# A change to a kernel

A Trainium2 kernel in raw Bass. Each change is traced through the code before it is run; then its result is given, and at the end why.

## The inputs

From the reference program:

~~~python
D_MODEL = 1024
BATCH = 1
SEQ = 1024
DEPTH = 1
DEC_BATCH = 8
DEC_SEQ = 1
PAST_LEN = 4096
PAGE_SIZE = 128
ATTN_WIDTH = D_MODEL // 2
POOL_WIDTH = D_MODEL - ATTN_WIDTH
N_HEADS = 8
HEAD_DIM = ATTN_WIDTH // N_HEADS
POOL_WINDOWS = (2, 4, 8, 16)
N_POOL_GROUPS = len(POOL_WINDOWS)
POOL_GROUP_DIM = POOL_WIDTH // N_POOL_GROUPS
POOL_STATE_LEN = max(POOL_WINDOWS) - 1
D_FF = -(-8 * D_MODEL // 768) * 256
IN_COLS = 3 * ATTN_WIDTH + N_HEADS + POOL_WIDTH
QBLOCK = 128
DEEPNORM_ALPHA = (2.0 * DEPTH) ** 0.25
DEEPNORM_BETA = (8.0 * DEPTH) ** -0.25
LN_EPS = 1e-5
NEG_INF = -1e30
kernel_name = "hymba_fox_poolformer_deepnorm_step"
~~~

The reference program's inputs, by name, type and shape:

~~~text
x_prompt: float32 [1, 1024, 1024]
x_sample: float32 [8, 1, 1024]
cache_k: float32 [1, 320, 128, 8, 64]
cache_v: float32 [1, 320, 128, 8, 64]
cache_logf: float32 [1, 320, 128, 8]
state_pool: float32 [1, 8, 15, 512]
page_table: int32 [8, 32]
w_in: float32 [1, 1024, 2056]
b_f: float32 [1, 8]
w_pool: float32 [1, 4, 128, 128]
pool_scale: float32 [1, 512]
w_o: float32 [1, 1024, 1024]
ln1_g: float32 [1, 1024]
ln1_b: float32 [1, 1024]
w_gate: float32 [1, 1024, 2816]
w_up: float32 [1, 1024, 2816]
w_down: float32 [1, 2816, 1024]
ln2_g: float32 [1, 1024]
ln2_b: float32 [1, 1024]
~~~

## The kernel

This version passes the check below. Parts that the changes do not touch are left out, as marked.

~~~python
from contextlib import ExitStack
import numpy as np
import concourse.bass as bass
from concourse import mybir
F32 = mybir.dt.float32
F32R = mybir.dt.float32r
I32 = mybir.dt.int32
U32 = mybir.dt.uint32
ALU = mybir.AluOpType
ACT = mybir.ActivationFunctionType
AX = mybir.AxisListType
P = 128
D = 1024
KC = D // P
ROWS = 1024
RT = ROWS // P
# ... lines 17 to 20 left out
PAIRS = H // 2
STEPS = 2 * RT
GROUPS = 4
STATE = 15
NPAGE = 32
CH = 4
NCH = NPAGE // CH
# ... lines 28 to 34 stand in the diff
DFF = 2816
FT = DFF // P
SCALE = HD ** -0.5
# ... lines 38 to 42 left out
WS = 3
# ... lines 44 to 51 left out
SLOTS = PAIRS * STEPS
def product_steps():
    share = [RT + 4 - s % RT for s in range(STEPS) for _ in range(2)]
# ... lines 55 to 150 left out
def numbered(names):
    return {name: n for n, name in enumerate(names)}
def build(nc, t):
    ctx = ExitStack()
    with ctx:
        def sb(name, shape, dt=F32):
            return ctx.enter_context(nc.sbuf_tensor(name, shape, dt))
        def sem(name):
# ... lines 159 to 168 stand in the diff
        AR = sb("AR", [P, 10 * D + 16])
        ident = sb("ident_sb", [P, P])
# ... lines 171 to 207 left out
        PSM = ctx.enter_context(nc.psum_tensor("PSM", [P, 8, HALF], F32))
# ... lines 209 to 219 left out
        def output_weights(m):
            if m == 2:
                lo = [WH[:, 2, :], WL[:, 2, :]]
                hi = [R2[:, 4, :], R2[:, 5, :]]
            else:
                part = (WH, WL) if m in (0, 3) else (R2, R2)
                at = 2 * (m in (1, 4))
                hi = [part[0][:, r, :] for r in range(2)]
                lo = [part[1][:, at + r, :] for r in range(2)]
            return [[x.rearrange("p (k n) -> p k n", n=OCW) for x in part] for part in (hi, lo)]
        def output_load(i, c):
            return 4 if c == 0 and i >= HRT else c
        def raw_weight(e):
            return (e + 2) % WS
        def weight_slot(kind, f):
            if kind == "D":
                return (WH[:, 2, :], WL[:, 2, :]) if f % 2 == 0 else (R2[:, 4, :], R2[:, 5, :])
# ... lines 237 to 240 left out
        TB = PSM[:, 4:6, :].rearrange("p a n -> p (a n)")
# ... lines 242 to 244 left out
        sc = SC[:].rearrange("p t h -> p (t h)")
        xs_raw, wf_raw = sc[:, 2 * KC * NB:3 * KC * NB], sc[:, 3 * KC * NB:]
# ... lines 247 to 260 stand in the diff
        LF, LS = ACC[:, 0:2, :], ACC[:, 2:4, :]
        GT = ACC[:, 0:2, :]
# ... lines 263 to 269 stand in the diff
        UN = WR[0:STATE, 2, AW:D]
        PROD = WR[32:32 + NB, 2, AW:D]
        XR = AR[:, 4 * D:8 * D].rearrange("p (i n) -> p i n", i=HRT)
        WP = QB[:].rearrange("p (g n) -> p g n", g=GROUPS)
        STT = WR[0:NB * STATE, 2, 0:AW]
# ... lines 275 to 282 left out
        HOME = [ACC[:, 7, :], ACC[:, 1, :], ACC[:, 2, :], ACC[:, 3, :]]
        def raw_product(n, m):
            kind, p = n % 3, n // 3
            dst = ACC[:, TILES[n] - 3 * PAIRS + GROUPS, :] if n >= 3 * PAIRS else (QX, KX[p % 2], VST)[kind]
# ... lines 287 to 296 left out
        LG2, LB2 = WR[:, 0, :], WR[:, 1, :]
# ... lines 298 to 306 left out
        def slots():
            return [(x, *divmod(x, STEPS)) for x in range(SLOTS + 2)]
        order, torder = ["F"], ["F", ("kn", 0)]
        for x, p, s in slots():
            order += [("s", x)] if x < SLOTS else []
            torder += [("g", x - 4)] if x in (4, 5) else []
            torder += [("vn", p)] if s == 1 and p < PAIRS else []
            torder += [("kn", p + 1)] if s == 11 and p + 1 < PAIRS else []
            torder += [("t", x - 1)] if 1 <= x <= SLOTS else []
# ... lines 316 to 322 stand in the diff
        def raw_slot(e):
            return e % WS if e < KC + 2 * WS else 0
# ... lines 325 to 328 left out
        xswf_ld, small_ld, raw_ld = sem("xswf_ld"), sem("small_ld"), [sem(f"raw_ld{n}") for n in range(WS)]
# ... lines 330 to 334 left out
        tb_full, tb_free = sem("tb_full"), sem("tb_free")
        ob_full, ob_free = sem("ob_full"), sem("ob_free")
# ... lines 337 to 341 left out
        suf_scan, conv_hi, conv_lo = sem("suf_scan"), sem("conv_hi"), sem("conv_lo")
        kn_st, vn_st, e_done, inv_done = sem("kn_st"), sem("vn_st"), sem("e_done"), sem("inv_done")
        pt_hi, vn_kept, home_done = sem("pt_hi"), sem("vn_kept"), sem("home_done")
# ... lines 345 to 352 left out
        ffn_ld = [sem(f"ffn_ld{n}") for n in range(WS)]
# ... lines 354 to 358 left out
        ke_ld = [sem(f"ke_ld{n}") for n in range(KE)]
        qw_ld = [sem("qw_ld0"), sem("qw_ld1")]
        qw_used, q_st, sc_st, sc_ld = (sem(n) for n in ("qw_used", "q_st", "sc_st", "sc_ld"))
        v_ld = [sem("v_ld0"), sem("v_ld1")]
        k_mul, k_red, v_used, bank6_zero = sem("k_mul"), sem("k_red"), sem("v_used"), sem("bank6_zero")
# ... lines 364 to 374 left out
        def _(sp):
# ... lines 376 to 384 left out
            def entry(e):
                if e >= WS:
                    before = max(n for n in range(e) if raw_slot(n) == raw_slot(e))
                    sp.wait_ge(ent_lo, before + 1)
                if e == 1 or e > KC:
                    src = t["w_in"][TILES[0 if e == 1 else e - KC]]
                else:
                    src = t["xT"][:, max(0, e - 1), :]
                sp.dma_start(WR[:, raw_slot(e), :], src).then_inc(raw_ld[raw_slot(e)], 16)
# ... lines 394 to 404 left out
            def query_weights(p):
                if p == 0:
                    sp.wait_ge(ent_lo, KC + WS + 1)
                elif p == 1:
                    sp.wait_ge(ent_lo, KC + 2 * WS)
                elif p == 2:
# ... lines 411 to 417 stand in the diff
                else:
                    pages(n, KE_SLOTS, n, t["cache_k"], ke_ld)
            def early_scores(b):
                sp.wait_ge(k_red, NKP * (b + 1))
# ... lines 422 to 426 left out
            for e in range(WS, KC + 2 * WS):
# ... lines 428 to 432 left out
            entry(KC + 2 * WS)
# ... lines 434 to 437 left out
            query_weights(2)
            query_weights(3)
# ... lines 440 to 451 stand in the diff
                    if ENTRY[n - 1] + 2 == x:
                        entry(KC + n)
# ... lines 454 to 459 left out
                for n in range(KE, EARLY):
                    if ERED[n - KE] == x:
                        if n % NKP == 0:
                            queries(n // NKP)
                        early_keys(n)
                        if n % NKP == KE - 1:
                            early_scores(n // NKP - 1)
                if x == ERED[-1] + 1:
                    early_scores(NE - 1)
                    sp.wait_ge(k_mul, EARLY)
                    sp.dma_start(WP, t["w_pool"]).then_inc(mix_ld, 16)
            def output_load_raw(m):
                if m >= 1:
                    sp.wait_ge(wo_lo, m)
                sp.dma_start(WR[:, 0:2, :].rearrange("p a n -> p (a n)"), t["w_o4"][OCHUNK[m]]).then_inc(wo_ld, 16)
            def keys(n):
                if n >= KS:
                    pages(EARLY + n, KR, n % KS, t["cache_k"], k_ld, k_red, EARLY + n - KS + 1)
                else:
                    pages(EARLY + n, KR, n, t["cache_k"], k_ld)
            def weight_tile(e):
                kind, f, _ = WORDER[e]
                if e >= WS:
                    sp.wait_ge(ffn_lo, e - WS + 1)
# ... lines 484 to 489 stand in the diff
            sp.wait_ge(s_free, U["s", SLOTS - 1] + 1)
            for i in range(HRT):
                if i == 2:
                    sp.wait_ge(ob_full, O["pv", SLOTS - 1] + 1)
                sp.dma_start(XR[:, i, :], t["x"][i * P:(i + 1) * P, :]).then_inc(xr_ld, 16)
            sp.wait_ge(ob_full, O["pv", SLOTS - 1] + 1)
            output_load_raw(2)
            sp.wait_ge(sn_st, 16 * 3)
            sp.wait_ge(ob_free, O["sw"] + 1)
            sp.wait_ge(tb_free, T["un"] + 1)
# ... lines 500 to 510 left out
            for i in range(HRT, RT):
                sp.dma_start(ACC[:, i, :], t["x"][i * P:(i + 1) * P, :]).then_inc(x_ld, 16)
# ... lines 513 to 527 left out
            def stream_tile(n):
                if n < 2:
                    sp.wait_ge(k_red, NB * NKP)
# ... lines 531 to 589 left out
            def store_half(i, half):
                hc = slice(half * HALF, (half + 1) * HALF)
                sp.dma_start(t["y_p"][i * P:(i + 1) * P, hc], ACC[:, i, hc]).then_inc(y_st, 16)
            for i in range(RT - 2):
                sp.wait_ge(n2_b, i + 1)
                sp.dma_start(t["y_p"][i * P:(i + 1) * P, :], ACC[:, i, :]).then_inc(y_st, 16)
# ... lines 596 to 606 left out
            sp.wait_ge(kn_st, 16 * PAIRS)
            sp.wait_ge(vn_st, 16 * PAIRS)
        @block.gpsimd
        def _(pool):
# ... lines 611 to 626 left out
            pool.wait_ge(ob_free, O["ft"] + 1)
            pool.dma_start(t["f_p"].rearrange("(i p) h -> p i h", p=P), f_rows).then_inc(misc_st, 16)
            pool.dma_start(t["f_s"], f_new[:]).then_inc(misc_st, 16)
            def multiply(n):
                b, c = divmod(n, NKP)
                if n < EARLY:
                    pool.wait_ge(ke_ld[n % KE], 16 * KP * (n // KE + 1))
# ... lines 634 to 643 left out
            def entry_rest(n):
# ... lines 645 to 648 left out
                pool.tensor_tensor(lo, WR[:, raw_slot(e), :], hi.bitcast(F32), ALU.subtract).then_inc(ent_lo, 1)
            for x, p, s in slots():
                if x == 6:
                    pool.wait_ge(tb_free, T["g", 1] + 1)
                    for b in range(NB):
                        pool.dma_start(G_d[b], GT[:, b // 4, (b % 4) * NPAGE * H:(b % 4 + 1) * NPAGE * H]).then_inc(g_st, 16)
                if s == 2 and 1 <= p < PAIRS - 1:
                    pool.wait_ge(conv_lo, 6 * p + 6)
                if s == 14 and p + 1 < PAIRS - 1:
                    pool.wait_ge(conv_lo, 6 * (p + 1) + 3)
                for n in range(2 * WS, NWT):
                    if ENTRY[n] + 1 == x:
                        entry_rest(n)
                for n in range(EARLY):
                    if EMUL[n] == x:
                        multiply(n)
            pool.wait_ge(kn_st, 16 * PAIRS)
            pool.wait_ge(tb_free, T["vn", PAIRS - 1] + 1)
            for at in WIN_AT:
                pool.memset(AR[:, at - 8:at], 0.0).then_inc(pads, 1)
            pool.wait_ge(pads, 2)
            for g in reversed(range(GROUPS)):
# ... lines 671 to 674 left out
                u = ACC[:, GROUPS + g, :]
# ... lines 676 to 685 left out
            pool.wait_ge(tb_free, T["un"] + 1)
            pool.dma_start(t["p_p"], UN).then_inc(misc_st, 16)
            pool.wait_ge(tb_free, T["sn", 1] + 1)
# ... lines 689 to 692 left out
            def rest(e):
# ... lines 694 to 696 left out
                pool.tensor_tensor(lo, WR[:, raw_weight(e), :], hi.bitcast(F32), ALU.subtract).then_inc(ffn_lo, 1)
# ... lines 698 to 710 left out
            for i in range(RT - 1):
# ... lines 712 to 715 left out
                pool.tensor_tensor(ACC[:, i, cols], ACC[:, i, cols], LB2[:, cols], ALU.add).then_inc(n2_b, 1)
        @block.scalar
        def _(act):
            def entry_hi(e):
                act.wait_ge(raw_ld[raw_slot(e)], raw_count(e))
                if e == 1 or e > KC:
                    n = 0 if e == 1 else e - KC
                    if n >= WS:
                        act.wait_ge(pt_full, 3 * (n - WS) + 3)
# ... lines 725 to 727 left out
                act.copy(dst, WR[:, raw_slot(e), :]).then_inc(ent_hi, 1)
            def keep(n, m):
# ... lines 730 to 732 left out
                elif 3 <= n < 3 * PAIRS:
                    kind, p = n % 3, n // 3
                    if kind == 0:
# ... lines 736 to 753 stand in the diff
                    act.copy(SST[:, TILES[n], :], third(n, m)[:, LASTW:])
                    act.copy(raw_product(n, m), third(n, m)[:, 0:LASTW]).then_inc(pt_free, 1)
            def query_hi(p, hh):
                a = slice(64 * hh, 64 * hh + 64)
                act.wait_ge(pt_free, 9 * p + 3)
                if p >= 1:
                    act.wait_ge(s_full, U["s", STEPS * (p - 1) + RT * hh + RT - 1] + 1)
                act.copy(R2[a, 3 * hh, :], QX[a, :]).then_inc(conv_hi, 1)
            def key_hi(p, hh, n):
                a, b = slice(64 * hh, 64 * hh + 64), slice(64 - 64 * hh, 128 - 64 * hh)
                act.wait_ge(pt_free, 9 * p + 6)
                if p >= 1:
                    act.wait_ge(s_full, U["s", STEPS * (p - 1) + RT * hh + RT - 1] + 1)
                act.copy(R2[(a, b)[n], 3 * hh + 1, :], KX[p % 2][a, :]).then_inc(conv_hi, 1)
            def store_rows(kind, p):
                if kind == "kn":
                    act.wait_ge(tb_free, T["kn", p] + 1)
                else:
                    act.wait_ge(vn_kept, p + 1)
                src, dst, stored = (KN, t["k_p"], kn_st) if kind == "kn" else (VN, t["v_p"], vn_st)
                act.dma_start(dst[:, p * P:(p + 1) * P].rearrange("(i q) n -> q i n", q=P),
                              src.rearrange("q (i n) -> q i n", i=RT)).then_inc(stored, 16)
# ... lines 776 to 789 stand in the diff
                act.wait_ge(ob_free, O["pv", STEPS * p + STEPS - 1] + 1)
                act.wait_ge(g_st, 16 * NB)
                act.copy(ACC[:, p, :], HOME[p]).then_inc(home_done, 1)
            def output_hi(m):
                act.wait_ge(wo_ld, 16 * (m + 1))
                if m == 0:
                    act.wait_ge(pt_full, 3 * (NWT - 1))
# ... lines 797 to 802 stand in the diff
                act.copy(hi, WR[:, 0:2, :]).then_inc(wo_hi, 1)
            def cat_rows_hi(half, k):
# ... lines 805 to 807 left out
                elif k < PAIRS:
                    act.wait_ge(ob_free, O["pv", STEPS * k + STEPS - 1] + 1)
# ... lines 810 to 812 left out
                act.copy(XH[:, k, hc], ACC[:, k, hc]).then_inc(cat_hi, 1)
            act.wait_ge(xswf_ld, 32)
            act.copy(XH[:, :, ROWS:], xs_raw.rearrange("p (k n) -> p k n", k=KC)).then_inc(small_hi, 1)
            act.copy(wfH[:].rearrange("p k n -> p (k n)"), wf_raw).then_inc(small_hi, 1)
            entry_hi(0)
            act.wait_ge(ent_hi, 2)
            for e in range(2, KC + WS):
                entry_hi(e)
            act.wait_ge(small_ld, 16 * 9)
            act.copy(identR[:], ident[:]).then_inc(cons_hi, 1)
            act.copy(causalR[:], causal).then_inc(cons_hi, 1)
# ... lines 824 to 837 left out
            entry_hi(KC + WS)
# ... lines 839 to 841 left out
            entry_hi(KC + WS + 1)
            entry_hi(KC + WS + 2)
            for x, p, s in slots():
                if x < SLOTS:
                    w = (x % RT + 1) * P
                    act.wait_ge(s_free, U["s", x] + 1)
                    act.activation(L[x % 2][:, 0:w], L[x % 2][:, 0:w], ACT.Exp, scale=-1.0,
                                   bias=negm[:, x % 2:x % 2 + 1], accum_out=rsum[:, x % 2:x % 2 + 1]
                                   ).then_inc(e_done, 1)
                if s == 1 and p < PAIRS:
                    value_rows(p)
                if s == 2 and p == 1:
                    keep_home(p - 1)
                if s == 3 and p < PAIRS:
                    store_rows("vn", p)
                if s == 11 and p + 1 < PAIRS:
                    key_rows(p + 1)
                if x < SLOTS:
                    for n, m, k in CHUNKS[p, 2 * s]:
                        if k == KC - 1:
                            keep(n, m)
                v = x - 1
# ... lines 864 to 872 stand in the diff
                            keep(n, m)
                if s == 10 and p + 1 < PAIRS:
# ... lines 875 to 882 left out
                for n in range(2 * WS, NWT):
                    if ENTRY[n] == x:
                        entry_hi(KC + n)
                if x == SLOTS - 3:
# ... lines 887 to 893 left out
            def tile_hi(e):
                kind, f, _ = WORDER[e]
                act.wait_ge(ffn_ld[raw_weight(e)], 16 * (e // WS + 1))
# ... lines 897 to 906 left out
                act.copy(weight_slot(kind, f)[0], WR[:, raw_weight(e), :]).then_inc(ffn_hi, 1)
# ... lines 908 to 910 left out
            def rows_hi(v):
                act.wait_ge(tb_full, T["x1", v] + 1)
                act.copy(XH[:, :, v * P:(v + 1) * P], TB.rearrange("p (k n) -> p k n", k=KC)).then_inc(x1_hi, 1)
            def rows_alpha(v):
                act.wait_ge(x1_hi, v + 1)
                act.mul(ACC[:, v, :], ACC[:, v, :], ALPHA).then_inc(n1_alpha, 1)
# ... lines 917 to 933 left out
            def hidden_hi(f):
                if f == FT - 1:
                    for half, ready, count, done in ((0, gu_half, 1, hh_half), (1, gu_done, FT, hh_done)):
                        hc = slice(half * HALF, (half + 1) * HALF)
                        act.wait_ge(ready, count)
                        act.copy(R2[:, 2, hc], GU[:, hc]).then_inc(done, 1)
                    return
                act.wait_ge(gu_done, f + 1)
                act.copy(R2[:, 2 * (f % 2), :], GU).then_inc(hh_done, 1)
# ... lines 943 to 946 left out
            def factors():
                act.wait_ge(ln2_ld, 32)
                act.wait_ge(silu_done, FT)
                act.copy(GB2, LG2).then_inc(n2_f, 1)
                act.wait_ge(e_var, 2)
                act.copy(BB2, LB2).then_inc(n2_lb, 1)
            def normalize(i):
                if i < RT:
# ... lines 955 to 958 left out
                    act.activation(GU, ACC[:, i, :], ACT.Square, bias=mv[:, i, 1:2], accum_out=sd[:, i, 1:2]).then_inc(n2_sq, 1)
                    act.wait_ge(n2_sq, i + 1)
                    act.activation(sd[:, i, 0:1], sd[:, i, 1:2], ACT.Sqrt, scale=1.0 / D, bias=eps[:]).then_inc(n2_sd, 1)
                if 1 <= i < RT:
# ... lines 963 to 965 left out
                    act.activation(ACC[:, v, :], ACC[:, v, :], ACT.Copy, scale=rs[:, v, 0:1]).then_inc(n2_y, 1)
# ... lines 967 to 969 left out
            def sample_partials(g):
# ... lines 971 to 976 left out
                act.copy(gu_s[:, 0:n], PSM[:, 7, 0:n]).then_inc(e_gs, 1)
# ... lines 978 to 1017 left out
        def _(pe):
# ... lines 1019 to 1022 left out
            def claim_tb(n):
                if n >= 1:
                    pe.wait_ge(tb_free, n)
# ... lines 1026 to 1052 left out
            for k in range(KC):
# ... lines 1054 to 1059 left out
                for at, (a, b) in enumerate(((0, 0), (1, 0), (0, 1))):
# ... lines 1061 to 1063 left out
                    for m in range(3):
                        ins = pe.matmul(fbank[m], w[a][:, k, :], x[b][:, k, m * TH:(m + 1) * TH],
                                        start=(k == 0 and at == 0), stop=(k == KC - 1 and at == 2))
                        if k == KC - 1 and at == 2 and m >= 1:
                            ins.then_inc((s_full, tb_full)[m - 1], 1)
# ... lines 1069 to 1077 left out
            pe.transpose(ob[0:NB, RT * H:(RT + 1) * H], fz[:, ROWS:FRW], ident[0:H, 0:H]).then_inc(ob_full, 1)
            claim_tb(T["kn", 0])
            pe.wait_ge(pt_free, 6)
            turn(lambda i: KX[0][:, i * P:(i + 1) * P]).then_inc(tb_full, 1)
            pe.wait_ge(cons_hi, 2)
            def scores(x, p, s):
                hh, i = s // RT, s % RT
                if i == 0:
                    pe.wait_ge(conv_hi, 6 * p + 3 * hh + 3)
                    pe.wait_ge(conv_lo, 6 * p + 3 * hh + 3)
                ps, w = claim(U["s", x]), (i + 1) * P
                for c in range(0, w, HALF):
                    n = min(HALF, w - c)
                    diag = c + n == w
                    for part in (1, 2):
                        ins = pe.matmul(ps[:, c:c + n], R2[:, 3 * hh, i * P:(i + 1) * P],
                                        R2[:, 3 * hh + part, c:c + n], start=(part == 1),
                                        stop=(part == 2 and not diag))
# ... lines 1096 to 1098 left out
            def weighted_values(v):
                p, at = divmod(v, STEPS)
                hh, i = at // RT, at % RT
                claim_ob(O["pv", v])
                pe.wait_ge(inv_done, v + 1)
                pe.transpose(OB[0:HD, 2 * P:3 * P], rinv[:, i, hh:hh + 1].to_broadcast([P, HD]), ident[:])
                pe.wait_ge(tb_free, T["t", v] + 1)
# ... lines 1106 to 1112 stand in the diff
                ps, at = claim(U["w", g]), window(g)
                pe.wait_ge(mix_ld, 16 * 3)
                for half in range(2):
# ... lines 1116 to 1119 left out
            def sample_queries(m):
                ob = claim_ob(O["q", m])
                for p in (2 * m, 2 * m + 1):
# ... lines 1123 to 1135 stand in the diff
                    pe.wait_ge(suf_scan, 2)
                    ob = claim_ob(O["c"])
                    for m in range(2):
                        ins = pe.matmul(ob[:, m * H:(m + 1) * H], cum, suftot[:, m, :], start=True, stop=True)
                    ins.then_inc(ob_full, 1)
                if x in (4, 5):
                    pe.wait_ge(ob_free, O["c"] + 1)
                    claim_tb(T["g", x - 4])
                    turn(lambda h: LS[:, x - 4, h * P:(h + 1) * P]).then_inc(tb_full, 1)
                if s == 1 and p < PAIRS:
                    claim_tb(T["vn", p])
                    pe.wait_ge(pt_free, 9 * p + 9)
                    turn(lambda i: VST[:, i * P:(i + 1) * P]).then_inc(tb_full, 1)
                if s == 11 and p + 1 < PAIRS:
                    claim_tb(T["kn", p + 1])
                    pe.wait_ge(pt_free, 9 * p + 15)
                    turn(lambda i: KX[(p + 1) % 2][:, i * P:(i + 1) * P]).then_inc(tb_full, 1)
                if x < SLOTS:
# ... lines 1154 to 1156 left out
                if 0 <= v < SLOTS:
                    claim_tb(T["t", v])
                    pe.wait_ge(e_done, v + 1)
                    turn(lambda i: L[v % 2][:, i * P:(i + 1) * P], n=v % RT + 1).then_inc(tb_full, 1)
                if x in MIXSLOT:
                    mixer(MIXSLOT[x])
# ... lines 1163 to 1168 stand in the diff
                for j in range(8):
                    ins = pe.transpose(TB[0:NB, j * P:(j + 1) * P], SST[:, 8 * m + j, :], ident[:])
                ins.then_inc(tb_full, 1)
            turn_sample(0)
            turn_sample(1)
            ob = claim_ob(O["sp"])
# ... lines 1175 to 1177 left out
            ins.then_inc(ob_full, 1)
            claim_tb(T["un"])
            pe.wait_ge(u_tail, GROUPS)
            for g in range(GROUPS):
                ins = pe.transpose(TB[0:STATE, g * P:(g + 1) * P], UT[:, g, 0:STATE], ident[:])
            ins.then_inc(tb_full, 1)
            mixer(0)
            def sample_mixer():
                ob = claim_ob(O["sw"])
# ... lines 1187 to 1189 left out
                ins.then_inc(ob_full, 1)
            def rows_turn(v):
                claim_tb(T["x1", v])
                pe.wait_ge(n1_b, v + 1)
                turn(lambda k: ACC[:, v, k * P:(k + 1) * P]).then_inc(tb_full, 1)
# ... lines 1195 to 1226 left out
            def first_unit(u):
# ... lines 1228 to 1231 left out
                if n == 0:
                    pe.wait_ge(tb_free, T["x1", HRT * (half + 1) - 1] + 1)
# ... lines 1234 to 1404 left out
        def _(dve):
            link = Chain(dve, dve_chain)
            def entry_lo(e):
# ... lines 1408 to 1413 left out
                dve.tensor_tensor(lo, WR[:, raw_slot(e), :], hi.bitcast(F32), ALU.subtract).then_inc(ent_lo, 1)
            def query_lo(p, hh):
                a, b = slice(64 * hh, 64 * hh + 64), slice(64 - 64 * hh, 128 - 64 * hh)
                dve.wait_ge(conv_hi, 6 * p + 3 * hh + 1)
                dve.tensor_tensor(R2[b, 3 * hh, :], QX[a, :], R2[a, 3 * hh, :].bitcast(F32), ALU.subtract
                                  ).then_inc(conv_lo, 1)
            def key_lo(p, hh, n):
                a, b = slice(64 * hh, 64 * hh + 64), slice(64 - 64 * hh, 128 - 64 * hh)
                dve.wait_ge(conv_hi, 6 * p + 3 * hh + 2)
                dve.tensor_tensor(R2[(a, b)[n], 3 * hh + 2, :], KX[p % 2][a, :], R2[a, 3 * hh + 1, :].bitcast(F32),
                                  ALU.subtract).then_inc(conv_lo, 1)
            def reduce_keys(n):
# ... lines 1426 to 1437 left out
                dve.tensor_reduce(out[:, c * KP:(c + 1) * KP, :].rearrange("p j h -> p (j h)"),
                                  keys.rearrange("p (a n) -> p a n", n=HD), AX.X, ALU.add).then_inc(k_red, 1)
            def mixer_input(g):
# ... lines 1441 to 1446 left out
                dve.scalar_tensor_tensor(out=win[:, 16:], in0=win[:, 16:], scalar=0.5 ** (g + 1), in1=u[:, 16:],
                                         op0=ALU.mult, op1=ALU.subtract).then_inc(d_done, 1)
            def mixer_output(g):
                dve.wait_ge(s_full, U["w", g] + 1)
                dve.wait_ge(u_tail, GROUPS - g)
                dve.tensor_scalar(ACC[:, GROUPS + g, :], S, psc[:, g:g + 1], None, ALU.mult).then_inc(s_free, 1)
# ... lines 1453 to 1465 left out
            def keep_sample(m):
                dve.wait_ge(tb_full, T["sn", m] + 1)
                dve.tensor_copy(SN[:, m * D:(m + 1) * D], TB[0:NB, :]).then_inc(tb_free, 1)
            dve.wait_ge(small_hi, 2)
            dve.tensor_tensor(wfL[:].rearrange("p k n -> p (k n)"), wf_raw,
                              wfH[:].rearrange("p k n -> p (k n)").bitcast(F32), ALU.subtract).then_inc(small_lo, 1)
            dve.tensor_tensor(XL[:, :, ROWS:], xs_raw.rearrange("p (k n) -> p k n", k=KC), XH[:, :, ROWS:].bitcast(F32),
                              ALU.subtract).then_inc(small_lo, 1)
            entry_lo(0)
            dve.wait_ge(raw_ld[1], 16)
            dve.tensor_copy(WH[:, tile_slot(0), :], WR[:, 1, :]).then_inc(ent_hi, 1)
# ... lines 1477 to 1481 left out
            dve.wait_ge(tb_full, T["F"] + 1)
            for m, bank in enumerate((0, 1, 4)):
                ins = dve.tensor_scalar(fz[:, m * TH:(m + 1) * TH], PSM[0:H, bank, 0:TH], bfc[:], None, ALU.add)
                ins.then_inc(tb_free if m == 2 else s_free if m == 1 else dve_chain, 1)
# ... lines 1486 to 1488 left out
            dve.wait_ge(tb_free, 1)
# ... lines 1490 to 1498 left out
            dve.tensor_tensor(fz, fz, fa, ALU.subtract).then_inc(f_done, 1)
            dve.wait_ge(f_done, 1)
            link(dve.tensor_tensor_scan(fnf[:, 0:ROWS], fone, fz[:, 0:ROWS], 0.0, ALU.mult, ALU.subtract))
# ... lines 1502 to 1504 left out
            dve.wait_ge(ob_full, O["ft"] + 1)
# ... lines 1506 to 1511 left out
            for n in range(WS):
                entry_lo(KC + WS + n)
            def output_rows(v):
                q, r = divmod(v, STEPS)
                hh, i = r // RT, r % RT
                rows, dims = slice(i * P, (i + 1) * P), slice(64 * hh, 64 * hh + HD)
                dve.wait_ge(ob_full, O["pv", v] + 1)
                if v == 0:
                    dve.wait_ge(conv_lo, 6)
# ... lines 1521 to 1528 stand in the diff
                dve.tensor_tensor(out, out, OB[0:HD, 2 * P:3 * P], ALU.mult).then_inc(ob_free, 1)
            for x, p, s in slots():
                if x < SLOTS:
# ... lines 1532 to 1536 left out
                    if x >= 2:
                        dve.wait_ge(tb_full, T["t", x - 2] + 1)
# ... lines 1539 to 1543 left out
                    key_lo(p + 1, 0, s - 12)
                if s == 0 and 1 <= p < PAIRS:
                    query_lo(p, 1)
# ... lines 1547 to 1554 stand in the diff
                if x in (3, 5):
                    m = (x - 3) // 2
                    dve.wait_ge(ob_full, O["q", m] + 1)
                    dve.tensor_copy(QB[0:NB, 2 * m * P:(2 * m + 2) * P], OB[0:NB, 0:2 * P]).then_inc(ob_free, 1)
                if x == 2:
                    dve.wait_ge(suf_scan, 2)
                    dve.wait_ge(ob_full, O["c"] + 1)
                    for m in range(2):
                        ls = LS[:, m, :].rearrange("p (h k) -> p h k", h=H)
                        tot = OB[:, m * H:(m + 1) * H].rearrange("p (h o) -> p h o", o=1).to_broadcast([P, H, P])
                        ins = dve.tensor_tensor(ls, tot, ls, ALU.subtract)
                    ins.then_inc(ob_free, 1)
                if x in (4, 5):
                    m = x - 4
                    dve.wait_ge(tb_full, T["g", m] + 1)
                    dve.tensor_copy(GT[:, m, :].rearrange("p (r h) -> p r h", h=H),
                                    TB.rearrange("p (h r) -> p r h", h=H)).then_inc(tb_free, 1)
                if s == 1 and p < PAIRS:
                    dve.wait_ge(vn_kept, p + 1)
                    parts = VHL.rearrange("p k h a n -> p (k h) a n")
                    dve.tensor_tensor(parts[:, :, 1, :], TB.rearrange("p (k n) -> p k n", n=HD),
                                      parts[:, :, 0, :].bitcast(F32), ALU.subtract).then_inc(tb_free, 1)
                v = x - 1
                if 0 <= v < SLOTS:
# ... lines 1579 to 1586 stand in the diff
                    if ERED[n] == x and EMUL.index(EMUL[n]) != n:
                        reduce_keys(n)
                if x in MIXSLOT:
# ... lines 1590 to 1594 left out
                    dve.tensor_copy(suftot[:, x, :], LS[:, x, :].rearrange("p (h k) -> p h k", h=H)[:, :, P - 1]
                                    ).then_inc(suf_scan, 1)
                if x + 1 in MIXSLOT:
# ... lines 1598 to 1603 stand in the diff
                cols = slice(c * OCW, (c + 1) * OCW)
                dve.scalar_tensor_tensor(out=ACC[:, i, cols], in0=(XR if i < HRT else ACC)[:, i, cols], scalar=ALPHA,
                                         in1=output_bank(n), op0=ALU.mult, op1=ALU.add).then_inc(o_free, 1)
# ... lines 1607 to 1616 left out
            def half_statistics(i, half):
                return dve.bn_stats(st[:, half, :], ACC[:, i, half * HALF:(half + 1) * HALF])
            def row_scale(i):
# ... lines 1620 to 1623 left out
                link(dve.scalar_tensor_tensor(out=ACC[:, i, :], in0=ACC[:, i, :], scalar=mv[:, i, 0:1], in1=LG,
                                              op0=ALU.subtract, op1=ALU.mult))
# ... lines 1626 to 1631 left out
            def rows_lo(v):
                cols = slice(v * P, (v + 1) * P)
                dve.wait_ge(x1_hi, v + 1)
                dve.tensor_tensor(XL[:, :, cols], TB.rearrange("p (k n) -> p k n", k=KC),
                                  XH[:, :, cols].bitcast(F32), ALU.subtract).then_inc(tb_free, 1)
            def row_maximum(b):
# ... lines 1638 to 1640 left out
                else:
                    dve.wait_ge(k_red, b * NKP + NKP)
# ... lines 1643 to 1652 left out
            def sample_columns():
                dve.wait_ge(ob_full, O["sw"] + 1)
# ... lines 1655 to 1658 left out
            def sample_inputs():
                dve.wait_ge(tb_free, T["sn", 1] + 1)
# ... lines 1661 to 1671 left out
            dve.wait_ge(ob_full, O["sp"] + 1)
            dve.tensor_tensor(SS, OB[:, 0:GROUPS * NB].rearrange("p (g b) -> p g b", g=GROUPS), us, ALU.add
                              ).then_inc(ob_free, 1)
            dve.wait_ge(ob_free, O["sp"] + 1)
# ... lines 1676 to 1679 left out
            dve.wait_ge(tb_full, T["un"] + 1)
            dve.wait_ge(k_red, EARLY)
            dve.tensor_copy(UN, TB[0:STATE, 0:AW]).then_inc(tb_free, 1)
# ... lines 1683 to 1728 left out
            def subtract_maximum(b):
                dve.wait_ge(m_b, b + 1)
                link(dve.tensor_copy(Mb[:], PSM[:, 7, 0:H]))
                dve.tensor_tensor(PR[:], scores_of(b), Mb[:].rearrange("p (o h) -> p o h", o=1).to_broadcast([P, NPAGE, H]),
                                  ALU.subtract).then_inc(m_sub, 1)
                dve.tensor_tensor(lsub[:], LNEW[:, bass.ds(b, 1), :].rearrange("p o h -> p (o h)"), Mb[0:NB, :],
                                  ALU.subtract).then_inc(m_sub, 1)
# ... lines 1736 to 1764 left out
            def hidden_lo(f):
                if f == FT - 1:
                    for half, ready, count, done in ((0, hh_half, 1, hl_half), (1, hh_done, FT, hl_done)):
                        hc = slice(half * HALF, (half + 1) * HALF)
                        dve.wait_ge(ready, count)
                        dve.tensor_tensor(R2[:, 3, hc], GU[:, hc], R2[:, 2, hc].bitcast(F32), ALU.subtract).then_inc(done, 1)
# ... lines 1771 to 1818 left out
            def normalize(s):
# ... lines 1820 to 1823 left out
                if s == RT:
# ... lines 1825 to 1832 left out
                    dve.tensor_tensor(ACC[:, RT - 2, HALF:], ACC[:, RT - 2, HALF:], BB2[:, HALF:], ALU.add).then_inc(n2_last, 1)
# ... lines 1834 to 1969 left out
        "w_in": tiles(pair_order, P), "wf": chunked(wf).reshape(P, -1), "bf": arr["b_f"].reshape(H, 1),
# ... lines 1971 to 1998 left out
~~~

## The check

Each version is built for the chip and then run in the instruction-level simulator with its race detector on. The run must end, and the outputs must be finite and agree with the reference within bounds. A version can fail by a data race, a semaphore race, a deadlock, NaN or inf, wrong values, a read of memory that it has not written, or a refusal by the build. The simulator fills memory that was never written with NaN and refuses most reads of bytes that still belong to an earlier tile.

## Change 1, to the kernel above

~~~diff
--- before.py
+++ after.py
@@ -28,7 +28,7 @@
 KP = 2
 NKP = NPAGE // KP
 KS = 3
-KE = 3
+KE = 2
 NE = 2
 EARLY = NE * NKP
 POOL_PAGES = 320
@@ -159,10 +159,14 @@
             return ctx.enter_context(nc.semaphore(name))
         XH = sb("XH", [P, KC, XW], F32R)
         XL = sb("XL", [P, KC, XW], F32R)
+        with nc.sbuf_tensor("SPLITW", [P, WS * D], F32R) as SPLITW:
+            pass
         WR = sb("WR", [P, WS, D])
         WH = sb("WH", [P, WS, D], F32R)
         WL = sb("WL", [P, WS, D], F32R)
         R2 = sb("R2", [P, 6, D], F32R)
+        with nc.sbuf_tensor("SPLITA", [P, RT * D], F32R) as SPLITA:
+            pass
         ACC = sb("ACC", [P, RT, D])
         with nc.sbuf_tensor("SPLIT", [P, 8 * D], F32R) as SPLIT:
             pass
@@ -247,14 +251,23 @@
         f_rows = sc[:, 3 * KC * NB:].rearrange("p (i h) -> p i h", h=H)
         PD, PND = PDN[:, 0], PDN[:, 1]
         L = [AR[:, n * D:(n + 1) * D] for n in (0, 1)]
-        PT = SPLIT[:, 2 * D:4 * D].rearrange("p (k a n) -> p k a n", k=RT, a=2)
+        def split_rows(v):
+            if v % 2 == 0:
+                home = SPLIT[:, 2 * D:4 * D]
+            elif v < SLOTS - STEPS:
+                home = SPLITA[:, 4 * D:6 * D]
+            elif v < SLOTS - RT:
+                home = SPLITW[:, D:3 * D]
+            else:
+                home = R2[:, 0:2, :].rearrange("p a n -> p (a n)")
+            return home.rearrange("p (k a n) -> p k a n", k=RT, a=2)
         NF = [AR[:, n * D:(n + 1) * D] for n in (4, 5)]
         VHL = SPLIT[:, 6 * D:8 * D].rearrange("p (k h a n) -> p k h a n", k=RT, h=2, a=2)
         VST = AR[:, 8 * D:9 * D]
         KN = AR[:, 9 * D:10 * D]
-        VN = ACC[:, 5, :]
+        VN = KN
         QX = ACC[:, 6, :]
-        KX = [ACC[:, 7, :], ACC[:, 4, :]]
+        KX = [ACC[:, 7, :], ACC[:, 3, :]]
         FRW = ROWS + NB
         fz, fa, fb, fnf = (AR[0:H, n * 1040:n * 1040 + FRW] for n in range(4))
         fone = AR[0:H, 4160:4160 + ROWS]
@@ -263,7 +276,7 @@
         scanmask = ACC[:, 4, :]
         cum = PR[:].rearrange("p t h -> p (t h)")[:, 0:P]
         SST = sc[:, 0:NWT * NB].rearrange("p (j b) -> p j b", b=NB)
-        KE_SLOTS = [ACC[:, 3, :], WR[:, 2, :], WR[:, 1, :]]
+        KE_SLOTS = [WR[:, 2, :], WR[:, 1, :]]
         EARLY_SCORES = [PR[:], PDN[:].rearrange("p a q n -> p (a q n)").rearrange("p (t h) -> p t h", h=H)]
         WIN_AT = (8 * D + 8, 9 * D + 16)
         SN = AR[0:NB, 2 * D:2 * D + NWT * P]
@@ -316,7 +329,7 @@
             order += [("w", MIXSLOT[x])] if x in MIXSLOT else []
         U = numbered(order + [("w", 0)])
         T = numbered(torder + [("sn", 0), ("sn", 1), "un"] + [("x1", i) for i in range(RT)])
-        O = numbered(["ft", ("pv", 0), "c", ("pv", 1), ("q", 0), ("pv", 2), ("pv", 3), ("q", 1)] + [("pv", x) for x in range(4, SLOTS)]
+        O = numbered(["ft", "c", ("pv", 0), ("q", 0), ("pv", 1), ("pv", 2), ("q", 1)] + [("pv", x) for x in range(3, SLOTS)]
                     + ["sp", "sw"])
         def entered(n):
             return 2 if n == 0 else KC + n + 1
@@ -411,7 +424,7 @@
                     sp.wait_ge(qw_used, 1)
                 else:
                     sp.wait_ge(ob_full, O["q", 0] + 1)
-                sp.dma_start(KE_SLOTS[1 + p % 2], t["w_in"][3 * p]).then_inc(qw_ld[p % 2], 16)
+                sp.dma_start(KE_SLOTS[p % 2], t["w_in"][3 * p]).then_inc(qw_ld[p % 2], 16)
             def early_keys(n):
                 if n >= KE:
                     pages(n, KE_SLOTS, n % KE, t["cache_k"], ke_ld, k_red, n - KE + 1)
@@ -440,12 +453,11 @@
             for x, p, s in slots():
                 if x == 6:
                     sp.wait_ge(tb_full, T["g", 1] + 1)
-                    early_keys(0)
                     sp.wait_ge(ob_free, O["q", 1] + 1)
                     sp.dma_start(q_d, QB[0:NB, :]).then_inc(q_st, 16)
                     sp.wait_ge(qw_used, 2)
+                    early_keys(0)
                     early_keys(1)
-                    early_keys(2)
                     sp.wait_ge(q_st, 16)
                     queries(0)
                 for n in range(2 * WS + 1, NWT):
@@ -484,6 +496,7 @@
                 sp.dma_start(WR[:, raw_weight(e), :], weight_source(kind, f)).then_inc(ffn_ld[raw_weight(e)], 16)
             sp.wait_ge(ent_lo, KC + NWT)
             sp.wait_ge(k_red, EARLY)
+            sp.wait_ge(ob_full, O["pv", SLOTS - RT - 1] + 1)
             output_load_raw(0)
             sp.dma_start(STT, t["state"]).then_inc(stt_ld, 16)
             output_load_raw(1)
@@ -736,18 +749,18 @@
                         act.wait_ge(conv_lo, 6 * (p - 1) + 4)
                     elif kind == 2:
                         act.wait_ge(tb_full, T["vn", p - 1] + 1)
-                    elif p >= 2:
+                    elif p == 1:
+                        act.wait_ge(tb_full, T["g", 1] + 1)
+                    else:
                         act.wait_ge(conv_lo, 6 * (p - 2) + 6)
                         act.wait_ge(tb_full, T["kn", p - 2] + 1)
                         if p == 2:
                             act.wait_ge(home_done, 1)
                 elif n >= 3 * PAIRS:
                     g = TILES[n] - 3 * PAIRS
-                    if g == 0:
-                        act.wait_ge(tb_full, T["kn", PAIRS - 1] + 1)
-                    act.wait_ge(conv_lo, 6 * (PAIRS - 1) + (6 if g == 0 else 4) if g in (0, 2) else 6 * (PAIRS - 1))
-                    if g == 1:
-                        act.wait_ge(vn_st, 16 * PAIRS)
+                    act.wait_ge(conv_lo, 6 * (PAIRS - 1) + 4 * (g == 2))
+                    if g <= 1:
+                        act.wait_ge(ob_full, O["pv", SLOTS - STEPS - 1] + 1)
                 if m < 2:
                     act.copy(raw_product(n, m), third(n, m)).then_inc(pt_free, 1)
                 else:
@@ -776,14 +789,14 @@
             def key_rows(p):
                 act.wait_ge(tb_full, T["kn", p] + 1)
                 if p >= 1:
-                    act.wait_ge(kn_st, 16 * p)
+                    act.wait_ge(vn_st, 16 * p)
                 act.copy(KN, TB).then_inc(tb_free, 1)
                 store_rows("kn", p)
             def value_rows(p):
                 act.wait_ge(tb_full, T["vn", p] + 1)
                 if p >= 1:
                     act.wait_ge(ob_full, O["pv", STEPS * p - 1] + 1)
-                    act.wait_ge(vn_st, 16 * p)
+                act.wait_ge(kn_st, 16 * (p + 1))
                 act.copy(VHL.rearrange("p k h a n -> p (k h) a n")[:, :, 0, :], TB.rearrange("p (k n) -> p k n", n=HD))
                 act.copy(VN, TB).then_inc(vn_kept, 1)
             def keep_home(p):
@@ -797,6 +810,8 @@
                 elif m < 3:
                     act.wait_ge(pt_full, 3 * NWT)
                     act.wait_ge(s_full, U["s", SLOTS - 1] + 1)
+                    if m == 1:
+                        act.wait_ge(ob_full, O["pv", SLOTS - 1] + 1)
                 else:
                     act.wait_ge(o_full, OINDEX[(HRT - 1, 0) if m == 3 else (RT - 1, 1)] + 1)
                 hi = (WH[:, 0:2, :], R2[:, 0:2, :], R2[:, 4:6, :], WH[:, 0:2, :], R2[:, 0:2, :])[m]
@@ -864,9 +879,11 @@
                 if 0 <= v < SLOTS:
                     n = v % RT + 1
                     act.wait_ge(tb_full, T["t", v] + 1)
-                    if v >= 1:
-                        act.wait_ge(ob_full, O["pv", v - 1] + 1)
-                    act.copy(PT[:, 0:n, 0, :], TB[:, 0:n * P].rearrange("p (k n) -> p k n", n=P)).then_inc(pt_hi, 1)
+                    if v >= 2:
+                        act.wait_ge(ob_full, O["pv", v - 2] + 1)
+                    if v == SLOTS - STEPS + 1:
+                        act.wait_ge(k_red, EARLY)
+                    act.copy(split_rows(v)[:, 0:n, 0, :], TB[:, 0:n * P].rearrange("p (k n) -> p k n", n=P)).then_inc(pt_hi, 1)
                 if x < SLOTS:
                     for n, m, k in CHUNKS[p, 2 * s + 1]:
                         if k == KC - 1:
@@ -1106,7 +1123,7 @@
                 pe.wait_ge(tb_free, T["vn", p] + 1)
                 for kt in range(i + 1):
                     ins = pe.matmul(OB[:, 0:2 * P], VHL[:, kt, hh].rearrange("p a n -> p (a n)"),
-                                    PT[:, kt].rearrange("p a n -> p (a n)"), start=(kt == 0), stop=(kt == i))
+                                    split_rows(v)[:, kt].rearrange("p a n -> p (a n)"), start=(kt == 0), stop=(kt == i))
                 ins.then_inc(ob_full, 1)
             def mixer(g):
                 pe.wait_ge(d_done, GROUPS - g)
@@ -1123,13 +1140,11 @@
                     pe.wait_ge(qw_ld[p % 2], 16 * (p // 2 + 1))
                     for k in range(KC):
                         ins = pe.matmul(ob[0:NB, (p % 2) * P:(p % 2 + 1) * P], xs_raw[:, k * NB:(k + 1) * NB],
-                                        KE_SLOTS[1 + p % 2][:, k * P:(k + 1) * P], start=(k == 0), stop=(k == KC - 1))
+                                        KE_SLOTS[p % 2][:, k * P:(k + 1) * P], start=(k == 0), stop=(k == KC - 1))
                     ins.then_inc(ob_full if p % 2 else qw_used, 1)
             for x, p, s in slots():
                 if x < SLOTS:
                     scores(x, p, s)
-                if x >= 2:
-                    weighted_values(x - 2)
                 if x in (3, 5):
                     sample_queries((x - 3) // 2)
                 if x == 2:
@@ -1163,6 +1178,8 @@
                 if x < SLOTS:
                     for n, m, k in CHUNKS[p, 2 * s + 1]:
                         product_step(n, m, k)
+                if x >= 2:
+                    weighted_values(x - 2)
             def turn_sample(m):
                 pe.wait_ge(pt_free, 3 * NWT)
                 claim_tb(T["sn", m])
@@ -1521,8 +1538,9 @@
                     dve.wait_ge(tb_free, T["kn", 0] + 1)
                 elif r == 0 and q == 1:
                     dve.wait_ge(g_st, 16 * NB)
-                elif r == 0 and q == 3:
-                    dve.wait_ge(k_red, EARLY)
+                elif r == 0 and q == PAIRS - 1:
+                    dve.wait_ge(conv_lo, 6 * PAIRS)
+                    dve.wait_ge(tb_full, T["kn", PAIRS - 1] + 1)
                 out = HOME[q][dims, rows]
                 link(dve.tensor_reduce(out, OB[0:HD, 0:2 * P].rearrange("p (a n) -> p n a", a=2), AX.X, ALU.add))
                 link(dve.tensor_tensor(out, out, OB[HD:P, 0:P], ALU.add))
@@ -1547,8 +1565,8 @@
                 if s == 1 and 1 <= p < PAIRS:
                     key_lo(p, 1, 0)
                     key_lo(p, 1, 1)
-                if x >= 2:
-                    output_rows(x - 2)
+                if x >= 3:
+                    output_rows(x - 3)
                 for n in range(EARLY):
                     if ERED[n] == x and EMUL.index(EMUL[n]) == n:
                         reduce_keys(n)
@@ -1579,8 +1597,9 @@
                     q, r = divmod(v, STEPS)
                     hh, i = r // RT, r % RT
                     dve.wait_ge(pt_hi, v + 1)
-                    dve.tensor_tensor(PT[:, 0:i + 1, 1, :], TB[:, 0:(i + 1) * P].rearrange("p (k n) -> p k n", n=P),
-                                      PT[:, 0:i + 1, 0, :].bitcast(F32), ALU.subtract).then_inc(tb_free, 1)
+                    part = split_rows(v)
+                    dve.tensor_tensor(part[:, 0:i + 1, 1, :], TB[:, 0:(i + 1) * P].rearrange("p (k n) -> p k n", n=P),
+                                      part[:, 0:i + 1, 0, :].bitcast(F32), ALU.subtract).then_inc(tb_free, 1)
                     dve.wait_ge(e_done, v + 1)
                     dve.reciprocal(rinv[:, i, hh:hh + 1], rsum[:, v % 2:v % 2 + 1]).then_inc(inv_done, 1)
                 for n in range(EARLY):
@@ -1598,6 +1617,7 @@
                     mixer_input(MIXSLOT[x + 1])
                 if x == SLOTS - 2:
                     output_lo(0)
+            output_rows(SLOTS - 1)
             def output(n):
                 i, c = OUTPUT[n]
                 dve.wait_ge(o_full, n + 1)
~~~

### Trace

1. Hunks in order.
- KE goes from 3 to 2, the number of early key slots.
- SPLITW (3·D, F32R) is placed and released before WR, and SPLITA (8·D) before ACC; both are alias views.
- PT is replaced by split_rows(v): AR rows 2-3 for even v, ACC rows 4-5 for odd v below 48, WR rows 1-2 for odd v below 56, R2 rows 0-1 after that. VN becomes KN, and KX[1] becomes ACC row 3.
- KE_SLOTS becomes WR row 2 and WR row 1.
- The O order becomes ft, c, pv0, q0, pv1, pv2, q1, pv3 and so on.
- Query weights use KE_SLOTS[p % 2]. In SP slot 6, `early_keys(0)` comes after qw_used.
- output_load_raw(0) gains a wait on pv55.
- The waits in keep, key_rows, value_rows and output_hi change.
- The Act split copy waits on pv(v-2), and on k_red at v = 49.
- PE reads split_rows(v), and `weighted_values(x - 2)` moves from just after scores to the end of slot x.
- DVE's output_rows runs at x-3, with one call after the loop; its waits for the last pair change.

2. Constants: PAIRS = 4, RT = 8, STEPS = 16, SLOTS = 64, NKP = 16, EARLY = 32. The aliases have the size of the tensor allocated next (WS·D against WR, RT·D against ACC), in the form SPLIT already has beside AR. No space is added.

3. Does the O numbering match the PE issue order? Slot 2 issues c, then pv0 at its end. Slot 3 issues q0, then pv1. Slot 4 issues pv2. Slot 5 issues q1, then pv3. That gives ft=0, c=1, pv0=2, q0=3, pv1=4, pv2=5, q1=6, pv3=7, and pv15=19. It agrees with the new list.

4. Does DVE free in that order? Slot 2 frees c. Slot 3 runs output_rows(0), then frees q0. Slot 4 frees pv1. Slot 5 frees pv2, then q1. The last loop slot, 65, frees pv62, and the added call frees pv63. The order holds.

5. Query weights: p = 0 still lands in WR row 2 and p = 1 in WR row 1, and `KE_SLOTS[p % 2]` on PE reads the same rows. `early_keys(0)` now overwrites WR row 2, after `sp.wait_ge(qw_used, 2)`. Closed by that wait.

6. KX[1] on ACC row 3 overlaps LS (rows 2-3). `elif p == 1: act.wait_ge(tb_full, T["g", 1] + 1)` comes after PE has turned both LS halves, so this closes. Rows 4-5 overlap scanmask: the first odd copy, v = 1, needs tb_full for t1, which PE issues in slot 2 after `pe.wait_ge(suf_scan, 2)`. That closes too.

7. VN = KN: value_rows(p) waits `kn_st, 16 * (p + 1)` and key_rows(p) waits `vn_st, 16 * p`. The stores alternate kn0, vn0, kn1, vn1, so each buffer use follows the previous store. For p = 0, kn0 is issued by key_rows(0) ahead of it. This holds.

8. What do the retained waits ask of the moved PE work? value_rows(p) runs on Act in slot x = 16p + 1. It keeps
`act.wait_ge(ob_full, O["pv", STEPS * p - 1] + 1)` for p >= 1. For p = 1 that is slot 17 and pv15, so ob_full >= 20. PE issues weighted_values(15) when x - 2 = 15, also slot 17. Before the change it stood directly after scores(17). Now it is the last item of slot 17.

9. T indices near there. F=0, kn0=1, vn0=2, t0=3, t1=4, t2=5, g0=6, t3=7, g1=8, t4=9, then t5=10 to t9=14, kn1=15, t10=16 to t15=21. Slot 17 adds vn1=22 and then t16=23.

10. PE in slot 17, in order:
- scores(17);
- `claim_tb(T["vn", p])` and the turn of VST, raising tb_full to 23;
- product steps;
- `claim_tb(T["t", v])` with v = 16, which is `pe.wait_ge(tb_free, 23)`;
- the turn of t16, then more product steps;
- weighted_values(15), which raises ob_full to 20.

The 23rd tb_free increment is the release of vn1.

11. Who releases vn1? DVE in slot 17, in the `s == 1` branch: `dve.wait_ge(vn_kept, p + 1)`, i.e. vn_kept >= 2, then the tensor_tensor with `.then_inc(tb_free, 1)`. Printed tb_free increments follow T order, and none of a later tile can come first, since PE has not issued t16.

12. Who raises vn_kept to 2? Only `act.copy(VN, TB).then_inc(vn_kept, 1)` in value_rows(1), after the wait ob_full >= 20 on the same Act stream. The chain is therefore: Act waits for pv15; PE reaches pv15 only past claim_tb(t16); that needs vn1 freed by DVE; DVE needs vn_kept = 2; Act gives it only after its wait for pv15. The cycle is closed.

13. Could ob_full reach 20 without pv15? The increments ahead of it are ft, c, q0, q1 and pv0 to pv14, which is 19. No later group can be issued by PE first. For p = 0 the wait is absent, so slot 1 passes and the block comes first at slot 17. Could PE get past the claim? TB is a single pair of banks, `PSM[:, 4:6, :]`, and the claim is an ordinary in-order wait. The Trainium skill's page on TensorE allows only LDWEIGHTS to be pulled ahead, and matmuls stay in program order.

14. In the earlier order, PE issued pv15 ahead of both claims. It needed only tb_free of t15 and inv_done 16, both from DVE slot 16, so the same Act wait could be met. The move alone makes the cycle.

15. Remaining places. keep_home(0), Act slot 18, waits on ob_free of pv15, which DVE gives in slot 18 once PE finishes slot 17; by itself that is acyclic. WR rows 1-2 for v = 49 are guarded by k_red EARLY, and the WR reload by pv55. R2 rows 0-1 from v = 57 come after the hh = 0 scores, and output_hi(1) waits for pv63. The EMUL and ERED schedules under KE = 2 are left out, so nothing is concluded from them.

16. Ranking. The Act, PE and DVE cycle in slot 17 is certain on every schedule and depends only on printed lines. No race or illegal operand shows up before it among the printed early accesses. The kernel should stop at x = 17 with Act on ob_full >= 20, PE on tb_free >= 23 and DVE on vn_kept >= 2.

Verdict before the run: it deadlocks (chance of passing: 3 in 100).

### Result

The version deadlocked.

~~~text
DeadlockException: Deadlock detected!
simulate(): machine quiescent with 10 timeline(s) still parked — deadlock:
  Core 0: ACT waits for PE, PE waits for ACT.
  Core 0: ACT is stuck at I-8577 (EventSemaphore, just before kernel.py:800): ob_full (Sem119) is 19 and must be >= 20. PE I-10623 (Matmult, kernel.py:1125) would add 1, but comes 21 instructions after I-10600, where PE is stuck; 50 more instructions would add to it.
  Core 0: PE is stuck at I-10600 (EventSemaphore, just before kernel.py:1066): tb_free (Sem118) is 22 and must be >= 23. ACT I-8672 (TensorCopy, kernel.py:793) would add 1, but comes 60 instructions after I-8577, where ACT is stuck; 63 more instructions would add to it.
  Core 0: DVE is stuck at I-17880 (TensorTensor, kernel.py:1593): vn_kept (Sem144) is 1 and must be >= 2. ACT I-8579 (TensorCopy, kernel.py:801) would add 1, but comes 2 instructions after I-8577, where ACT is stuck; 2 more instructions would add to it.
  Core 0: PL is stuck at I-7876 (TensorTensor, kernel.py:655): ke_ld0 (Sem193) is 128 and must be >= 160. SP I-373 (DMACopy, kernel.py:396) would add 16, but comes 1 instruction after I-19957, where SP is stuck; 23 more instructions would add to it.
  Core 
~~~

## Trying a fix

Steps 10 to 12 already found this: ACT's ob_full 19 of 20, PE's tb_free 22 of 23 and DVE's vn_kept 1 of 2 form that cycle. Separately, `VN = KN` leaves Pool's pad memset waiting only for kn_st while the last vn store may still read KN.

~~~diff
--- before.py
+++ after.py
@@ -677,4 +677,5 @@
                         multiply(n)
             pool.wait_ge(kn_st, 16 * PAIRS)
+            pool.wait_ge(vn_st, 16 * PAIRS)
             pool.wait_ge(tb_free, T["vn", PAIRS - 1] + 1)
             for at in WIN_AT:
@@ -1162,4 +1163,6 @@
                     pe.wait_ge(pt_free, 9 * p + 9)
                     turn(lambda i: VST[:, i * P:(i + 1) * P]).then_inc(tb_full, 1)
+                    if p >= 1:
+                        weighted_values(x - 2)
                 if s == 11 and p + 1 < PAIRS:
                     claim_tb(T["kn", p + 1])
@@ -1179,5 +1182,5 @@
                     for n, m, k in CHUNKS[p, 2 * s + 1]:
                         product_step(n, m, k)
-                if x >= 2:
+                if x >= 2 and (s != 1 or p == PAIRS):
                     weighted_values(x - 2)
             def turn_sample(m):
~~~

In slots 17, 33 and 49 the previous pair's last product now precedes the claim that needs the new value rows freed. Its inputs come from DVE slot 16's kind, and pv14's release precedes DVE's vn_kept wait. O order and space stay unchanged. The added vn_st wait comes after Pool's loop. The main risk is a hidden second fault in the later KE = 2 schedule or the reused rows. Chance of passing: 60 in 100.

The patched version passed the check.

The run confirms that the build, the race checks and the outputs hold with the earlier `weighted_values(x - 2)`; the patched version was not run on a chip. It cures the cycle and keeps every wait. It gives up the late placement in slots 17, 33 and 49 only; by the printed lines, the call's old place straight after `scores(x, p, s)` should serve there too (not run). The `vn_st` hunk was not tested alone, so its need is not proven by a run. The memset did not wait only for kn_st, as the try says: it also waited for the tb_free release of the last value rows, but that release does not show that their store has finished reading KN.

## Why change 1 failed

The rule is that a wait must be reachable for its producer without anything the waiter releases later in its own stream. It comes from the code's in-order waits; the Trainium skill's page on debugging hangs names an unsatisfiable set of semaphore waits as a cause. Before the change, PE's early call protected these lines. The Act wait must stay, as it keeps VHL from being overwritten under the earlier pair's reads. A chip would hang too (not run).

The trace in hindsight. The forecast of a deadlock was right, and steps 8 to 13 decided it. Step 7 is false where it says "each buffer use follows the previous store": it omits Pool's memset of `AR[:, at - 8:at]` at 9·D + 16, which writes inside KN, now also VN. In the failing version no printed wait there is for the last vn store, so a race is possible (not run). The patched version adds `pool.wait_ge(vn_st, 16 * PAIRS)`, which closes the gap and plays no part in the cycle. Step 14 is false in "needed only": pv15 also passes `claim_ob(O["pv", v])`, whose body is left out. The first run stopped at slot 17 and left the later EMUL and ERED schedules of step 15 open; the patched version passes with them unchanged.

To carry over. When a producer call is moved later in its stream, list every wait of other engines that its increment must satisfy, and check that nothing now ahead of the call needs, directly or through a third engine, what those waiters release after that wait. When two buffers are merged, recheck every later writer of those bytes against the stores of both.
